# A change to a kernel

A Trainium2 kernel in Tile for eight cores. Each change is traced through the code before it is run; then its result is given, and at the end why.

## The inputs

From the reference program:

~~~python
D_MODEL = 1024
BATCH = 1
SEQ = 1024
DEPTH = 1
CTX_LEN = 256
GRID_W = 64
HEAD_DIM = 64
BRANCH_WIDTH = 512
N_BRANCH = 3
A_HEADS = 8
A_KV_HEADS = 2
WINDOW = 128
B_HEADS = 8
B_KV_HEADS = 2
C_HEADS = 4
C_DK = 128
C_DV = 128
CHUNK = 64
BLOCK = 128
D_FF = 2816
CONV_W = 3
ROPE_THETA = 10000.0
AXIS_ROPE_DIM = HEAD_DIM // 2
N_MOD = 6
EPS = 1e-6
NEG_BIG = -1e30
PROJ_SIZES = (A_HEADS * HEAD_DIM, A_KV_HEADS * HEAD_DIM, A_KV_HEADS * HEAD_DIM,
              B_HEADS * HEAD_DIM, B_KV_HEADS * HEAD_DIM, B_KV_HEADS * HEAD_DIM,
              C_HEADS * C_DK, C_HEADS * C_DK, C_HEADS * C_DK, C_HEADS * C_DV, C_HEADS * C_DV,
              N_BRANCH * D_MODEL)
PROJ_WIDTH = sum(PROJ_SIZES)
kernel_name = 'hybrid_gated_swa_axial_hgrn2_dit'
_drawn_inputs = setup_float32
def setup_float32(seed: int = 0) -> dict:
    key = jax.random.key(0)
    ks = jax.random.split(key, 22)
    nrm = lambda k, shape, s: jax.random.normal(k, shape, jnp.float32) * s
    L = DEPTH
    return {
        'x': nrm(ks[0], (BATCH, SEQ, D_MODEL), 1.0),
        'c': nrm(ks[1], (BATCH, D_MODEL), 1.0),
        'ctx': nrm(ks[2], (BATCH, CTX_LEN, D_MODEL), 1.0),
        'c_ctx': nrm(ks[3], (D_MODEL,), 1.0),
        'w_mod': nrm(ks[4], (L, D_MODEL, N_MOD * D_MODEL), 0.5 * D_MODEL ** -0.5),
        'b_mod': nrm(ks[5], (L, N_MOD * D_MODEL), 0.02),
        'norm_mix': 1.0 + nrm(ks[6], (L, D_MODEL), 0.05),
        'norm_ffn': 1.0 + nrm(ks[7], (L, D_MODEL), 0.05),
        'w_in': nrm(ks[8], (L, D_MODEL, PROJ_WIDTH), D_MODEL ** -0.5),
        'sink_a': nrm(ks[9], (L, A_HEADS), 0.5),
        'qn_b': 1.0 + nrm(ks[10], (L, HEAD_DIM), 0.05),
        'kn_b': 1.0 + nrm(ks[11], (L, HEAD_DIM), 0.05),
        'lb_fwd': nrm(ks[12], (L, C_HEADS * C_DK), 1.0),
        'lb_bwd': nrm(ks[13], (L, C_HEADS * C_DK), 1.0),
        'gn_c': 1.0 + nrm(ks[14], (L, C_DV), 0.05),
        'w_branch': nrm(ks[15], (L, N_BRANCH, BRANCH_WIDTH, D_MODEL), BRANCH_WIDTH ** -0.5),
        'w_out': nrm(ks[16], (L, D_MODEL, D_MODEL), D_MODEL ** -0.5),
        'w_up': nrm(ks[17], (L, D_MODEL, 2 * D_FF), D_MODEL ** -0.5),
        'w_dw': nrm(ks[18], (L, CONV_W, 2 * D_FF), CONV_W ** -0.5),
        'b_dw': nrm(ks[19], (L, 2 * D_FF), 0.02),
        'w_down': nrm(ks[20], (L, D_FF, D_MODEL), D_FF ** -0.5),
        'norm_final': 1.0 + nrm(ks[21], (D_MODEL,), 0.05),
    }
def setup_float32(seed=0):
    import zlib
    import numpy as np
    out = dict(_drawn_inputs(seed))
    spreads = {}
    factors = {'ctx': 4.834,
     'b_mod': 2.888,
     'norm_mix': 6.753,
     'norm_ffn': 3.6,
     'sink_a': 8.0,
     'qn_b': 8.0,
     'kn_b': 8.0,
     'gn_c': 8.0,
     'b_dw': 22.115}
    for name, (base, spread) in spreads.items():
        noise = np.random.default_rng([zlib.crc32(name.encode()), seed]).standard_normal(out[name].shape)
        drawn = base * np.exp(spread * noise) if base else spread * noise
        out[name] = jnp.asarray(drawn.astype(out[name].dtype))
    for name, factor in factors.items():
        out[name] = (out[name] * factor).astype(out[name].dtype)
    return out
def setup_inputs():
    return {k: jnp.asarray(v).astype(jnp.bfloat16) for k, v in setup_float32(0).items()}
~~~

## The kernel

This version passes the check below. Parts that the changes do not touch are left out, as marked.

~~~python
import numpy as np
import ml_dtypes
from contextlib import ExitStack
from concourse import mybir
import concourse.bass as bass
from concourse.libnrt import PhysicalAddress, logical_to_physical_core_id, get_dma_mask_from_physical
BF = mybir.dt.bfloat16
F32 = mybir.dt.float32
I32 = mybir.dt.int32
U8 = mybir.dt.uint8
AF = mybir.ActivationFunctionType
OP = mybir.AluOpType
AX = mybir.AxisListType
G8 = [list(range(8))]
EPS = 1e-6
def input_shard_spec():
    ax = ("core_a", "core_b", "hbm")
    return {"x": (None, ax, None), "ctx": (None, ax, None)}
def _tables():
    p = np.arange(128)
    ident = (p[:, None] == p[None, :]).astype(np.float32)
    anti = (p[:, None] + p[None, :] == 127).astype(np.float32)
# ... lines 23 to 26 left out
    B = 1
# ... lines 28 to 47 left out
def kernel(tc, ins, outs):
    with ExitStack() as es:
        _body(tc, ins, outs, es)
def _body(tc, ins, outs, es):
    nc = tc.nc
    T, SP = nc.tensor, nc.sync
# ... lines 54 to 57 left out
        def __init__(self, eng):
            self.eng = eng
        def __getattr__(self, n):
            f = getattr(self.eng, n)
            if n not in names:
                return f
            def g(*a, **k):
                i = f(*a, **k)
                return tc.keep_in_program_order(i) if hold[0] else i
            return g
    V, A, P = InOrder(nc.vector), InOrder(nc.scalar), InOrder(nc.gpsimd)
    act, tt, ts, stt = A.activation, V.tensor_tensor, V.tensor_scalar, V.scalar_tensor_tensor
    strict = [True]
    def pin(i):
        return tc.keep_in_program_order(i) if strict[0] else i
    def ptt(*a):
        return tc.keep_in_program_order(P.tensor_tensor(*a))
    def mm(*a, **k):
        return pin(T.matmul(*a, **k))
    def tr(*a):
        return pin(T.transpose(*a))
    def run(g, n=None):
        while n is None or n > 0:
            if next(g, 0) == 0:
                return
            n = None if n is None else n - 1
# ... lines 84 to 91 left out
    ps = es.enter_context(tc.psum_pool(name="ps", bufs=4))
    pa = es.enter_context(tc.psum_pool(name="pa", bufs=2))
    def pst(shape, dt=F32):
        return ps.tile(shape, dt, name="mm")
    def psh(shape, dt=F32):
        return pa.tile(shape, dt, name="hg")
    slots = {"KT": "s0", "Sall": "s3", "qhp": "s3", "mg": "s3", "xo": "s3", "fB": "s18", "xm": "s19", "X0": "s18", "X1": "s0", "X3": "s5",
             "E": "s19", "dSl": "s19", "Rm": "s17", "mr": "s17", "pay": "s5", "tg": "s5", "mgb": "s6", "qf": "s6",
             "mT": "s7", "kh2": "s7", "mgb1": "s8", "xmb": "s8", "gch": "s40", "dgm": "s40", "kh0": "s8", "h2T": "s9", "sc": "s9", "kls": "s11", "ch": "s11", "ob0": "s11", "ob1": "s15",
             "osend": "s12", "payc": "s12", "xhT": "s13", "vct": "s30", "kcs": "s30", "Kp": "s31", "yc": "s31", "kc": "s32", "VAl": "s32", "kl": "s15", "Sb": "s14", "gc": "s13", "xh": "s18", "cx": "s3", "junk0": "s14", "junk": "s14", "gfin": "s22",
             "qT0": "s20", "qT1": "s21", "kh1": "s22", "kh3": "s23"}
    def sb(shape, dt, name):
        return cp.tile(shape, dt, name=name, tag="t" + slots.get(name, "_" + name))
    KT = sb([128, 10, 4, 192], BF, "KT")
    VV = sb([128, 10, 4, 65], BF, "VV")
# ... lines 107 to 126 left out
    def send(i, dst, src, pat):
        kind = "rearrange" if "S f" in pat.split("->")[0] or "S e" in pat.split("->")[0] else "repeat"
        return i, dst, cc.remote_dma_broadcast_einops(dst, src, remote_sem=cc.sems[i], **{kind: pat})
    def wait(t_):
        cc.wait_inc(cc.sems[t_[0]], t_[2], acquire=[t_[1]])
    A2A, AG = "R p S f -> S p R f", "R p f -> S p R f"
    xt = sb([128, 1024], BF, "xt")
    cx = sb([32, 1024], BF, "cx")
    rows = sb([64, 128], BF, "rows")
    cbf = sb([128, 384], BF, "cbf")
    ident, anti, ones = cbf[:, 0:128], cbf[:, 128:256], cbf[:, 256:384]
    def rowload(eng, i, nm, n):
        src = ins[nm][:] if nm == "c_ctx" else ins[nm][0]
        eng.dma_start(out=rows[i:i + n], in_=src.rearrange("(a b) -> a b", b=128))
# ... lines 141 to 144 left out
    A.dma_start(out=xt[:], in_=ins["x"][0])
    P.dma_start(out=cx[:], in_=ins["ctx"][0])
    rowload(P, 0, "norm_mix", 8)
    rowload(P, 8, "norm_ffn", 8)
# ... lines 149 to 154 left out
    def wload(parts, shape=(128, 8, 512), w=None):
        w = wp.tile(list(shape), BF, name="w") if w is None else w
        for o, i in parts:
            dst = o(w)
            h = max(1, dst.shape[1] // 2)
            for lo, hi in ((0, h), (h, dst.shape[1])) if dst.shape[1] > 1 and len(parts) == 1 else ((0, dst.shape[1]),):
                ins_ = SP.dma_start(out=dst[:, lo:hi], in_=i[:, lo:hi])
                loads.append(ins_)
                if gate:
                    tc.add_manual_dep(ins_.ins, gate[0].ins.name, mybir.DependencyInfo(mybir.DependencyClass.Sync, mybir.DependencyReason.DATA), reason="halo first")
                if len(loads) > 3:
                    tc.add_manual_dep(ins_.ins, loads[-4].ins.name, mybir.DependencyInfo(mybir.DependencyClass.Sync, mybir.DependencyReason.DATA), reason="pace")
# ... lines 167 to 178 left out
    def later(out, in_):
        small.append(lambda: SP.dma_start(out=out, in_=in_))
# ... lines 181 to 189 left out
    def win(c0):
        return wload([(lambda w: w[:], w_in[:, :, c0:c0 + 512])])
# ... lines 192 to 213 left out
    def rstd_of(*a):
        h, hold[0] = hold[0], False
        r = rstd_(*a)
        hold[0] = h
        return r
    def rstd_(ss, n, name, np_=None, w=None):
        np_, w = np_ or ss.shape[0], w or ss.shape[1]
        def t_(sfx, dt=F32):
            return tp.tile([128, w], dt, name="r%d%s" % (w, sfx))[0:np_]
# ... lines 223 to 242 left out
    def rstd_sq(ss, name):
        t = sb([128, 2], F32, name)
        V.reduce_sum(t[:, 0:1], ss[:], axis=AX.X)
        act(t[:, 1:2], t[:, 0:1], AF.Sqrt, scale=1.0 / 1024, bias=epst[:])
        V.reciprocal(t[:, 0:1], t[:, 1:2])
        return t[:, 0:1]
# ... lines 249 to 255 left out
    def gather(dst, src, pat, **kw):
        pairs = [(dst, src)] if not isinstance(dst, list) else list(zip(dst, src))
        with tc.collective(replica_groups=G8, shared_outs=[d for d, _ in pairs], sems=len(pairs)) as cc:
            ns = [cc.remote_dma_broadcast_einops(d, s, remote_sem=r, **{kw.get("kind", "repeat"): pat}) for (d, s), r in zip(pairs, cc.sems)]
            for (d, s), r, n in zip(pairs, cc.sems, ns):
                cc.wait_inc(r, n, acquire=[d])
    def pms(*a):
        tc.keep_in_program_order(P.memset(*a))
# ... lines 264 to 268 left out
    E = sb([128, 8, 128], F32, "E")
# ... lines 270 to 294 left out
    ssc = sb([32, 1], F32, "ssc")
    act(junk[0:32], cx[:], AF.Square, accum_out=ssc[:])
    rx = rstd_of(ssx, 1024, "rx")
    rc = rstd_of(ssc, 1024, "rc")
    xh = sb([128, 1024], BF, "xh")
    ts(xh[:], xt[:], rx, None, OP.mult)
    ch = sb([32, 1024], BF, "ch")
    ts(ch[:], cx[:], rc, None, OP.mult)
    xp = pst([128, 8, 128], BF)
    for k in range(8):
# ... lines 305 to 316 left out
    tt(mods[:], mod_g[:].rearrange("p r (i c) -> p (r i) c", c=2), vecT[:, 16:32].unsqueeze(2).broadcast_to([128, 16, 2]), OP.add)
    s1 = sb([128, 8, 2], F32, "s1")
    stt(s1[:], mods[:, 8:16], 1.0, vecT[:, 0:8].unsqueeze(2).broadcast_to([128, 8, 2]), OP.add, OP.mult)
    hT = sb([128, 8, 160], BF, "hT")
    for k in range(8):
        ts(hT[:, k, 0:128], xhT[:, k, 0:128], s1[:, k, 0:1], mods[:, k, 0:1], OP.mult, OP.add)
        if k % 2:
            act(hT[:, k, 128:160], xhT[:, k, 128:160], AF.Identity, bias=mods[:, k, 1:2], scale=s1[:, k, 1:2])
        else:
            ts(hT[:, k, 128:160], xhT[:, k, 128:160], s1[:, k, 1:2], mods[:, k, 1:2], OP.mult, OP.add)
    zqs, qbs = {}, {}
    def qproj(br, w):
        z = pa.tile([128, 512], F32, name="acc")
        for k in range(8):
            mm(z[:], lhsT=hT[:, k, 0:128], rhs=w[:, k, :], start=k == 0, stop=k == 7)
        zqs[br] = z
    def qfin(br):
        rt = P.tensor_tensor if br == 0 else tt
        z = zqs[br]
        qn = tp.tile([128, 512], F32, name="qn", bufs=1)
# ... lines 337 to 343 left out
        qb = tp.tile([128, 8, 64], BF, name="qb", bufs=3)
# ... lines 345 to 347 left out
        a_ = tp.tile([128, 8, 64], F32, name="dg", bufs=1)
        b_ = tp.tile([128, 8, 64], F32, name="rpa", bufs=1)
        sw = src.rearrange("p h (a b) -> p h a b", b=2)[:, :, :, ::-1]
        rt(a_[:], src, tab[:, 0].unsqueeze(1).broadcast_to([128, 8, 64]), OP.mult)
        yield 1
        rt(b_[:].rearrange("p h (a b) -> p h a b", b=2), sw, tab[:, 1].rearrange("p (a b) -> p a b", b=2).unsqueeze(1).broadcast_to([128, 8, 32, 2]), OP.mult)
        yield 1
        rt(qb[:], a_[:], b_[:], OP.add)
        yield 1
    def qtrans(br, qb):
        qp = pst([64, 8, 128], BF)
        for h in range(8):
            tr(qp[:, h], qb[:, h], ident)
        act(qTs[br][0:64], qp[:], AF.Copy)
    def ssum64(src, n, np_):
        sq = tp.tile([128, 512], F32, name="sq", bufs=1)
        act(sq[0:np_, 0:n * 64], src, AF.Square)
        ss = tp.tile([128, 8], F32, name="ss8")
        V.reduce_sum(ss[0:np_, 0:n], sq[0:np_, 0:n * 64].rearrange("p (a b) -> p a b", b=64), axis=AX.X)
        return ss
    def fproj(dr, w):
        for h in range(4):
# ... lines 370 to 372 left out
            th = tp.tile([128, 160], F32, name="thf")
# ... lines 374 to 380 left out
    kvp = pa.tile([128, 512], F32, name="acc")
    for k in range(8):
        mm(kvp[:], lhsT=hT[:, k, 0:128], rhs=wkv[:, k, :], start=k == 0, stop=k == 7)
    kvc = pa.tile([128, 512], F32, name="acc")
# ... lines 385 to 396 left out
    for t_, i in ((tq, 0), (tk, 1)):
        sw = qkn[:, i].rearrange("p (a b) -> p a b", b=2)[:, :, ::-1]
        tc.keep_in_program_order(P.tensor_tensor(t_[:, 1, 0], t_[:, 0, 0], qkn[:, i], OP.mult))
        tc.keep_in_program_order(P.tensor_tensor(t_[:, 1, 1].rearrange("p (a b) -> p a b", b=2), t_[:, 0, 1].rearrange("p (a b) -> p a b", b=2), sw, OP.mult))
    for t_ in aug:
        pms(t_, 0.0)
# ... lines 403 to 406 left out
    ka = tp.tile([128, 256], F32, name="ka", bufs=1)
    act(ka[:, 0:128], kvp[:, 0:128], AF.Copy)
    sq = tp.tile([128, 512], F32, name="sq", bufs=1)
# ... lines 410 to 416 left out
    rpa = tp.tile([128, 512], F32, name="rpa", bufs=1)
    rpb = tp.tile([128, 512], F32, name="rpb", bufs=1)
# ... lines 419 to 428 left out
    kcn = tp.tile([128, 512], F32, name="qn", bufs=1)
# ... lines 430 to 433 left out
    n0 = send(0, Rf, payF, A2A)
    Kp = sb([64, 4, 192], BF, "Kp")
    kt = pst([64, 4, 128], BF)
    for i in range(4):
        tr(kt[:, i], kk[:, i], ident)
    act(Kp[:, :, 0:128], kt[:], AF.Copy)
    kt = pst([64, 8, 32], BF)
    for i in range(8):
        tr(kt[:, i], kc[:, i], ident[0:32, 0:32])
    act(Kp[:, :, 128:160], kt[:, 0:4], AF.Copy)
    act(Kp[:, :, 160:192], kt[:, 4:8], AF.Copy)
    n3 = send(3, kvdst[0], Kp[:].rearrange("p a b -> p (a b)"), AG)
    n4 = send(4, kvdst[1], Vp[:].rearrange("p a b -> p (a b)"), AG)
    qhp = sb([128, 4, 8, 64], BF, "qhp")
    fB = sb([128, 7, 8, 64], BF, "fB")
    kl = sb([128, 8, 128], BF, "kl")
    kcx = sb([128, 8, 32], BF, "kcx")
    dirv = V.snap(pid_v % 2)
# ... lines 452 to 456 left out
    def cqp():
        for h in range(4):
            z = pst([128, 128])
            for k in range(8):
                mm(z[:], lhsT=wcq[:, k, h * 128:(h + 1) * 128], rhs=hT[:, k, 0:128], start=k == 0, stop=k == 7)
            th = tp.tile([128, 160], F32, name="thf")
            act(th[:, 0:128], z[:], AF.Tanh, scale=0.5)
            stt(pqv[:, 2 * h, 0:128], th[:, 0:128], 1.0, z[:], OP.add, OP.mult)
            V.tensor_copy(pqv[:, 2 * h + 1, 0:128], pqv[:, 2 * h, 0:128][:, ::-1])
    def ci1():
        z = pst([128, 512])
        for k in range(8):
            mm(z[:], lhsT=hT[:, k, 0:128], rhs=wci[:, k, :], start=k == 0, stop=k == 7)
        act(pay2[:, :, 0, 128:256], z[:].rearrange("p (h e) -> p h e", h=4), AF.Copy, scale=0.5)
    def ci2():
        z = pst([128, 512])
        mm(z[:], lhsT=anti, rhs=pay2[:, :, 0, 128:256], start=True, stop=True)
        act(pay2[:, :, 1, 128:256], z[:].rearrange("p (h e) -> p h e", h=4), AF.Copy)
        ns[1] = send(1, Rqv32, payQV, A2A)
    def ci3():
        z2 = pst([128, 512])
        for k in range(8):
            mm(z2[0:32], lhsT=hT[:, k, 128:160], rhs=wci[:, k, :], start=k == 0, stop=k == 7)
        act(payc2[:, :, 0], z2[0:32].rearrange("p (h e) -> p h e", h=4), AF.Copy, scale=0.5)
    def ci4():
        z2 = pst([128, 512])
        mm(z2[0:32], lhsT=anti[0:32, 96:128], rhs=payc2[:, :, 0], start=True, stop=True)
        act(payc2[:, :, 1], z2[0:32].rearrange("p (h e) -> p h e", h=4), AF.Copy)
        ns[2] = send(2, Rc[:], payc[:], A2A)
    kx, zl, S0s = {}, {}, []
    def lv(li):
        B = 1 << (li - 1)
        nb = 128 // (2 * B)
        v5 = lambda t_: t_.rearrange("p s (b h t) -> p s b h t", b=nb, h=2)
        return B, nb, v5, v5(Fl), v5(E[:])
    def f_init():
        wait(n0)
        ts(E[:], Fl, -1.0, 1.0, OP.mult, OP.add)
        act(kl[:], Fl, AF.Copy, scale=-1.0, bias=1.0)
    def f_k(li, on_pool=False):
        B, nb, v5, f5, k5 = lv(li)
        if B == 1:
            kx[li] = kl[:]
        else:
            kx[li] = kh[li % 4][:]
# ... lines 502 to 508 left out
    def f_f(li):
        B, nb, v5, f5, k5 = lv(li)
        if nb > 1:
            tt(f5[:, :, :, 1], f5[:, :, :, 1], f5[:, :, :, 0, B - 1:B].broadcast_to([128, 8, nb, B]), OP.mult)
        else:
            tt(f5[:, :, 0, 1], f5[:, :, 0, 1], f5[:, :, 0, 0, B - 1:B].broadcast_to([128, 8, B]), OP.mult)
    def q_lv(li):
        B, nb, v5, f5, k5 = lv(li)
        pk = lambda t_: t_.rearrange("p s (b t) -> p s b t", b=nb)
        tt(pk(qhp[:, li % 4]), v5(qv)[:, :, :, 1], pk(fB[:, li - 1]), OP.mult)
    def s_lv(li):
        kx_, qx = (kl[:], qv) if li == 0 else (kx[li], qhp[:, li % 4])
        if li < 6:
            n = 16 if li else 32
# ... lines 523 to 550 left out
    def sc_diag():
        for b in range(4):
            c = slice(32 * b, 32 * b + 32)
            P.tensor_copy(sc[c, :, c], sct[c])
# ... lines 555 to 557 left out
    def k_last():
        act(kh[0][:], E[:], AF.Copy)
    def q_last():
        P.tensor_tensor(qf[:], qv, Fl, OP.mult)
    def k_tr():
        kp_ = pst([128, 8, 128], BF)
        for s in range(8):
            tr(kp_[:, s], kh[0][:, s], ident)
        act(kls[:], kp_[:], AF.Copy)
    def d_s():
        for hf in range(2):
            z = pst([128, 4, 128])
            for s in range(4):
                mm(z[:, s], lhsT=kls[:, hf * 4 + s], rhs=vv[:, hf * 4 + s], start=True, stop=True)
            V.tensor_copy(dSl[:, hf * 4:hf * 4 + 4], z[:])
# ... lines 573 to 603 left out
    Sb = sb([128, 8, 128], BF, "Sb")
    def scan():
        V.tensor_copy(Sall[:, bass.ds(order[0], 1)], S0s[0][:].unsqueeze(1))
        for i in range(7):
            d, d1 = order[i], order[i + 1]
            stt(Sall[:, bass.ds(d1, 1)].rearrange("p a b -> p (a b)"), Sall[:, bass.ds(d, 1)].rearrange("p a b -> p (a b)"),
                Fl[:, bass.ds(d, 1), 127:128].rearrange("p a b -> p (a b)"), dSl[:, bass.ds(d, 1)].rearrange("p a b -> p (a b)"), OP.mult, OP.add)
        act(Sb[:, 0:4], Sall[:, 0:4], AF.Copy)
        V.tensor_copy(Sb[:, 4:8], Sall[:, 4:8])
    def o_out():
        for hf in range(2):
            z = pst([128, 4, 128])
            for s in range(4):
                sl = hf * 4 + s
                mm(z[:, s], lhsT=sc[:, sl], rhs=vv[:, sl], start=True, stop=False)
                mm(z[:, s], lhsT=qf[:, sl], rhs=Sb[:, sl], start=False, stop=True)
            act(osend[:, hf * 4:hf * 4 + 4], z[:], AF.Copy)
# ... lines 621 to 624 left out
    def attn_k():
        P.tensor_copy(kcl[0:64], KT[0:64, 1:9, :, 128:160].rearrange("p r a b -> p a r b"))
        P.tensor_copy(vct[:], KT[0:64, 1:9, :, 160:192].rearrange("p r a b -> p a r b"))
    def attn_v():
        vps = pst([128, 2, 4, 64], BF)
        for j in range(2):
            for i in range(4):
                tr(vps[:, j, i], vct[:, i, 4 * j:4 * j + 4].rearrange("p a b -> p (a b)"), ident[0:64, 0:64])
        act(Vc[:, :, :, 0:64], vps[:], AF.Copy)
    pv = V.snap(pid_v + 0)
    def attn_l():
        for g in range(2):
            V.tensor_copy(KAl[0:64, g], KT[0:64, bass.ds(pv, 3), g, 0:128])
        V.tensor_copy(VAl[:], VV[:, bass.ds(pv, 3), 0:2, :])
# ... lines 639 to 674 left out
    def x_gen(br, g):
# ... lines 676 to 684 left out
        y = pa.tile([128, 4, 65], F32, name="acc")
# ... lines 686 to 693 left out
        def scores(c):
            kx, vx, mk = chunks[c]
            z = pst([128, 4, 128])
            mm(z[:], lhsT=kx, rhs=qT[:, 4 * g:4 * g + 4], start=True, stop=mk is None)
            if mk is not None:
                mm(z[:], lhsT=mk, rhs=ident.unsqueeze(1).broadcast_to([128, 4, 128]), start=False, stop=True)
            pt = tp.tile([128, 4, 128], BF, name="pt", bufs=3)
            act(pt[:], z[:], AF.Exp)
            zs.append(pt)
# ... lines 703 to 708 left out
            for i in range(4):
                mm(y[:, i], lhsT=zs[c][:, i], rhs=chunks[c][1], start=(c == 0 and i == 0), stop=(c == n - 1 and i == 3), skip_group_check=True)
        den = tp.tile([128, 4], F32, name="den")
        if br == 0:
            tt(den[:], y[:, :, 64], esk[:, 4 * g:4 * g + 4], OP.add)
        else:
            V.tensor_copy(den[:], y[:, :, 64])
        rin = tp.tile([128, 4], F32, name="rin")
        V.reciprocal(rin[:], den[:])
        tt(yall[br][:, g * 256:(g + 1) * 256].rearrange("p (h d) -> p h d", h=4), y[:, :, 0:64], rin[:].unsqueeze(2).broadcast_to([128, 4, 64]), OP.mult)
    gc = sb([128, 512], F32, "gc")
    tg = sb([128, 6, 512], BF, "tg")
    gch = sb([128, 128], F32, "gch")
    tc.keep_in_program_order(P.tensor_scalar(gch[:], gnr[:], 0.5, None, OP.mult))
    def gates():
        for n_, i in enumerate((-1, 4, 5, 2, 3, 0, 1)):
            w = wcg if i < 0 else wgt[i]
            z = pa.tile([128, 512], F32, name="acc") if n_ < 3 else pst([128, 512])
            for k in range(8):
                mm(z[:], lhsT=hT[:, k, 0:128], rhs=w[:, k, :], start=k == 0, stop=k == 7)
                if k == 3:
                    yield 1
            if i >= 0:
                act(tg[:, i], z[:], AF.Tanh, scale=0.5)
            else:
                th = tp.tile([128, 512], F32, name="sq", bufs=1)
                act(th[:], z[:], AF.Tanh, scale=0.5)
                stt(gc[:], th[:], 1.0, z[:], OP.add, OP.mult)
                gcv = gc[:].rearrange("p (h e) -> p h e", h=4)
                P.tensor_tensor(gcv, gcv, gch[:].unsqueeze(1).broadcast_to([128, 4, 128]), OP.mult)
            yield 1
    mod2 = sb([128, 32], F32, "mod2")
    s4 = sb([128, 8], F32, "s4")
    mod_s2 = sb([128, 4], F32, "mod_s2")
    dwT = sb([128, 4, 44], F32, "dwT")
    def mod_a():
        mp = pst([128, 4])
        for i in range(4):
            for k in range(8):
                mm(mp[:, i:i + 1], lhsT=wm25[:, k, i * 128:(i + 1) * 128], rhs=scT[:, 0, k:k + 1], start=k == 0, stop=k == 7)
        V.tensor_copy(mod_s2[:], mp[:])
        ns[6] = send(6, mod_g2[:], mod_s2[:], AG)
    def mod_b():
        tt(mod2[:], mod_g2[:].rearrange("p a b -> p (a b)"), vecT[:, 32:64], OP.add)
        stt(s4[:], mod2[:, 16:24], 1.0, vecT[:, 8:16], OP.add, OP.mult)
    def ffn_v():
        for i in range(2):
            z = pst([128, 88], BF)
            tr(z[:], dwr[i][:], ident[0:88, 0:88])
            act(dwT[:, 2 * i:2 * i + 2].rearrange("p a b -> p (a b)"), z[:], AF.Copy)
        P.tensor_scalar(dwT[:, :, 0:22], dwT[:, :, 0:22], 0.5, None, OP.mult)
    mrs = []
    def rows_():
        mr = sb([128, 1536], F32, "mr")
        mrs.append(mr)
        m2b = mr[:, 1024:1536].bitcast(BF)
        for name, col0, scale in ((0, 0, 0.5), (1, 24, 1.0)):
            dg = tp.tile([128, 8, 128], BF, name="dg", bufs=1)
            P.tensor_tensor(dg[:], ident.unsqueeze(1).broadcast_to([128, 8, 128]), mod2[:, col0:col0 + 8].unsqueeze(2).broadcast_to([128, 8, 128]), OP.mult)
            yield 1
            for j in range(2):
                z = pst([128, 512])
                mm(z[:], lhsT=ones, rhs=dg[:, 4 * j:4 * j + 4].rearrange("p a b -> p (a b)"), start=True, stop=True)
                act((mr if name else m2b)[:, j * 512:(j + 1) * 512], z[:], AF.Copy, scale=scale)
            yield 1
    wbr, wout = [], []
    wupv = ins["w_up"][0].rearrange("(k p) n -> p k n", p=128)
    wdv = ins["w_down"][0].rearrange("(k p) d -> p k d", p=128)
    fw = {}
    def ffw(nm, n_, w=None):
        if (nm, n_) not in fw:
            if nm == "U":
                fw[nm, n_] = wload([(lambda w: w[:, :, 0:256], wupv[:, :, n_ * 256:n_ * 256 + 256]),
                                    (lambda w: w[:, :, 256:512], wupv[:, :, 2816 + n_ * 256:2816 + n_ * 256 + 256])], (128, 8, 512), w)
            else:
                m = min(4, 22 - 4 * n_)
                fw[nm, n_] = wload([(lambda w: w[:, 0:m, :], wdv[:, 4 * n_:4 * n_ + m, :])], (128, 4, 1024), w)
        return fw[nm, n_]
    def wx(i):
        if i == 0:
            ffw("U", 0, sb([128, 8, 512], BF, "X0"))
        elif i == 1:
            for n_ in (("D", 0), ("U", 1), ("U", 2)):
                ffw(*n_)
        elif i == 2:
            x1 = sb([128, 2, 4096], BF, "X1")
            ffw("D", 1, x1[:, 0].rearrange("p (a b) -> p a b", a=4))
            ffw("U", 3, x1[:, 1].rearrange("p (a b) -> p a b", a=8))
        elif i == 3:
            ffw("U", 4)
        elif i == 4:
            ffw("D", 2)
        elif i == 5:
            ffw("U", 5, sb([128, 8, 512], BF, "X3"))
    def wl():
        for n in (2, 1, 0):
            wbr.append(wload([(lambda w: w[:], ins["w_branch"][0, n].rearrange("(k p) d -> p k d", p=128))], (128, 4, 1024)))
        wo = ins["w_out"][0].rearrange("(k p) d -> p k d", p=128)
        for j in range(2):
            wout.append(wload([(lambda w: w[:], wo[:, 4 * j:4 * j + 4, :])], (128, 4, 1024)))
    yc = sb([128, 512], BF, "yc")
    def yc_():
        zo = pst([128, 512])
        ov = orecv[:].rearrange("p (h d) e -> p h d e", d=2)
        mm(zo[:].rearrange("p (h e) -> p h e", h=4), lhsT=ident, rhs=ov[:, :, 0], start=True, stop=False)
        mm(zo[:].rearrange("p (h e) -> p h e", h=4), lhsT=anti, rhs=ov[:, :, 1], start=False, stop=True)
        osq = tp.tile([128, 512], F32, name="sq", bufs=1)
        act(osq[:], zo[:], AF.Square)
        sso = sb([128, 4], F32, "sso")
        V.reduce_sum(sso[:], osq[:].rearrange("p (h e) -> p h e", h=4), axis=AX.X)
        yg = tp.tile([128, 512], F32, name="rpa", bufs=1)
        tt(yg[:], zo[:], gc[:], OP.mult)
        ro = rstd_of(sso, 128, "ro")
        yield 1
        tt(yc[:].rearrange("p (h e) -> p h e", h=4), yg[:].rearrange("p (h e) -> p h e", h=4), ro.unsqueeze(2).broadcast_to([128, 4, 128]), OP.mult)
    mg = sb([128, 1024], F32, "mg")
    mgb1 = sb([128, 1024], BF, "mgb1")
    mgb = sb([128, 1024], BF, "mgb")
    def scale_out(i):
        w = wout[i // 2][:, 2 * (i % 2):2 * (i % 2) + 2]
        m2b = mrs[0][:, 1024:1536].bitcast(BF)
        tt(w, w, m2b.unsqueeze(1).broadcast_to([128, 2, 1024]), OP.mult)
    def merge(i, n, y):
        yp = pst([128, 4, 128], BF)
        for k in range(4):
            tr(yp[:, k], y[:, k * 128:(k + 1) * 128], ident)
        yT = tp.tile([128, 4, 128], BF, name="yT")
        act(yT[:], yp[:], AF.Copy)
        yield 1
        for j in range(2):
            z = pst([128, 512])
            for k in range(4):
                mm(z[:], lhsT=yT[:, k], rhs=wbr[i][:, k, j * 512:(j + 1) * 512], start=k == 0, stop=k == 3)
            sl = slice(j * 512, (j + 1) * 512)
            if i == 0:
                stt(mg[:, sl], tg[:, 2 * n + j], 1.0, z[:], OP.add, OP.mult)
            else:
                tmp = tp.tile([128, 512], F32, name="rpb", bufs=1)
                stt(tmp[:], tg[:, 2 * n + j], 1.0, z[:], OP.add, OP.mult)
                P.tensor_tensor(mgb1[:, sl], mg[:, sl], tmp[:], OP.add)
            yield 1
    zout = []
    def warm(n, z):
        for _ in range(n):
            mm(z[:, 0:512], lhsT=ident, rhs=xt[:, 0:512], start=True, stop=True)
    def merge_a():
        zz = [psh([128, 512]) for _ in range(2)]
        yTs = []
        for h in range(2):
            yp = (pa.tile([128, 2, 128], BF, name="acc") if h else pst([128, 2, 128], BF))
            for k in range(2):
                tr(yp[:, k], yall[0][:, (2 * h + k) * 128:(2 * h + k + 1) * 128], ident)
            yT = tp.tile([128, 2, 128], BF, name="yT")
            act(yT[:], yp[:], AF.Copy)
            if h == 0:
                yield 1
                act(warmq[:, 0:1], epst[:], AF.Sqrt)
            else:
                mts = [pst([128, 4, 128]) for _ in range(2)]
                for i in range(8):
                    mm(mts[i // 4][:, i % 4], lhsT=mgb1[:, i * 128:(i + 1) * 128], rhs=ident, start=i % 4 == 0, stop=False, skip_group_check=True)
                zout.extend(mts + [pst([128, 512]), pst([128, 256])])
                for j in range(2):
                    mm(zout[2 + j][:], lhsT=ident, rhs=xt[:, (0, 512)[j]:(512, 768)[j]], start=True, stop=False)
            for j in range(2):
                for k in range(2):
                    mm(zz[j][:], lhsT=yT[:, k], rhs=wbr[2][:, 2 * h + k, j * 512:(j + 1) * 512], start=h + k == 0, stop=h + k == 2)
                if h == 1:
                    sl = slice(j * 512, (j + 1) * 512)
                    stt(mgb[:, sl], tg[:, j], 1.0, zz[j][:], OP.add, OP.mult)
            yield 1
    mk = {}
    def lazy(nm):
        mk_ = {"s0": lambda: s_gen(1, 0), "s1": lambda: s_gen(1, 1), "s2": lambda: s_gen(0, 0), "s3": lambda: s_gen(0, 1),
               "x0": lambda: x_gen(1, 0), "x1": lambda: x_gen(1, 1), "x2": lambda: x_gen(0, 0), "x3": lambda: x_gen(0, 1),
               "cx": ctx_gen, "g": gates, "yc": yc_, "rw": rows_, "m0": lambda: merge(0, 2, yc), "m1": lambda: merge(1, 1, yall[1]), "m2": merge_a}
        if nm in mk_ and nm not in mk:
            mk[nm] = mk_[nm]()
        return mk.get(nm)
    def osnd():
        wait(send(7, orecv[:], osend[:], "R p S f -> S p R f"))
    def step(t_):
        nm = t_.split(":")[0]
        ar = int(t_.split(":")[1]) if ":" in t_ else None
        if lazy(nm) is not None:
            run(mk[nm], ar or 1)
        elif nm in ("K", "Kp"):
            f_k(ar, nm == "Kp")
        elif nm == "QP":
            qproj(ar, (waq, wbq)[ar])
            mk["q%d" % ar] = qfin(ar)
        elif nm == "QT":
            qtrans(ar, qbs[ar])
        elif nm == "W":
            wait({0: n0, 3: n3, 4: n4}.get(ar) or ns[ar])
        else:
            f_ = {"cq": cqp, "c1": ci1, "c2": ci2, "c3": ci3, "c4": ci4, "F0": f_init, "F": f_f, "Q": q_lv, "L": s_lv, "E": e_lv, "dg": sc_diag, "kl": k_last,
                  "ql": q_last, "kt": k_tr, "dS": d_s, "scan": scan, "o": o_out, "osnd": osnd, "ak": attn_k, "av": attn_v, "al": attn_l,
                  "sw": scale_out, "ma": mod_a, "mb": mod_b, "fv": ffn_v, "wl": wl, "wx": wx}[nm]
            f_() if ar is None else f_(ar)
    seq = """QP:1 cq q1 F0 K:1 c1 F:1 q1 c2 q1:3 W:3 W:4 ak c3 K:2 F:2 QT:1 c4 QP:0 K:3 q0 F:3 W:1 W:2 s0 Kp:4 Q:1 L:0 Q:2 L:1 E:0 F:4 s0 g Kp:5 L:2 E:1 Q:3 g s0 L:3 E:2 F:5 Kp:6 Q:4 g s0 L:4 E:3 F:6 K:7 Q:5 g s0 L:5 E:4 F:7 kl cx ql q0:3 Q:6 g s0 L:6 E:5 Q:7 wx:0 g s0 L:7 s0 av E:6 E:7 s0:9 kt g s1 x0 s1 x0 g dg s1 x0 dS s1 x0 g cx s1 x0 QT:0 s1 x0 cx s1 x0 s1:9 scan x0 g x0 ma al x0 g s2 x0 s2 o osnd x0 g x0:9 x1 s2 x1 s2 x1 g s2 x1 s2:9 x1 s3 g:2 wl wx:1 x1 s3 x1 W:6 mb s3 x1 s3 rw x1 yc s3:9 x1 rw x1 rw yc x1 fv rw x1 x2 x1:9 sw:0 wx:2 m0 x2 sw:1 m0 x2 m0 wx:3 sw:2 x2 m1 x2 sw:3 m1 x2:9 x3 m1 wx:4 x3 m2 x3 x3:9 m2:9 wx:5"""
    for t_ in seq.split():
        step(t_)
    m5r = mrs[0][:, 0:1024]
    gfin = sb([128, 1024], BF, "gfin")
    A.dma_start(out=gfin[:], in_=ins["norm_final"][:].unsqueeze(0).broadcast_to([128, 1024]))
    junk = sb([128, 1024], BF, "junk")
    mT = sb([128, 8, 128], BF, "mT")
    xm = sb([128, 1024], F32, "xm")
    ssm = sb([128, 4], F32, "ssm")
    mts = zout[0:2]
    zq = [zout[2], zout[3], psh([128, 256])]
    cols = [slice(0, 512), slice(512, 768), slice(768, 1024)]
    wz = pa.tile([128, 512], F32, name="acc")
    mm(zq[2][:], lhsT=ident, rhs=xt[:, cols[2]], start=True, stop=False)
    warm(1, wz)
    for h in range(2):
        for k in range(4):
            mm(mts[h][:, k], lhsT=mgb[:, (4 * h + k) * 128:(4 * h + k + 1) * 128], rhs=ident, start=False, stop=k == 3, skip_group_check=True)
        act(mT[:, 4 * h:4 * h + 4], mts[h][:], AF.Copy)
    warm(1, wz)
    xmb = sb([128, 1024], BF, "xmb")
    for j, c in enumerate(cols):
        for k in range(8):
            mm(zq[j][:], lhsT=mT[:, k], rhs=wout[k // 4][:, k % 4, c], start=False, stop=k == 7)
        if j == 0:
            V.tensor_copy(xm[:, c], zq[0][:])
            act(junk[:, c], xm[:, c], AF.Square, accum_out=ssm[:, 0:1])
            V.tensor_copy(xmb[:, c], xm[:, c])
        else:
            act(junk[:, c], zq[j][:], AF.Square, accum_out=ssm[:, j:j + 1])
            if j == 1:
                V.tensor_copy(xmb[:, c], zq[j][:])
    warm(5, wz)
    rmt = sb([128, 2], F32, "rm")
    V.reduce_sum(rmt[:, 0:1], ssm[:, 0:3], axis=AX.X)
    V.tensor_copy(xmb[:, cols[2]], zq[2][:])
    act(rmt[:, 1:2], rmt[:, 0:1], AF.Sqrt, scale=1.0 / 1024, bias=epst[:])
    act(warmq[:, 0:1], epst[:], AF.Tanh)
    V.reciprocal(rmt[:, 0:1], rmt[:, 1:2])
    dgm = sb([128, 128], BF, "dgm")
    ts(dgm[:], ident, rmt[:, 0:1], None, OP.mult)
    h2T = sb([128, 8, 130], BF, "h2T")
    zh = pst([128, 8, 2])
    for k in range(8):
        mm(zh[:, k], lhsT=xmb[:, k * 128:(k + 1) * 128], rhs=dgm[:, 0:128:127], start=True, stop=True)
    hps = [pst([128, 4, 128]) for _ in range(2)]
    for k in range(8):
        mm(hps[k // 4][:, k % 4], lhsT=xmb[:, k * 128:(k + 1) * 128], rhs=dgm[:], start=True, stop=True)
    hal_s = sb([128, 2, 8], BF, "hal_s")
    zt = sb([128, 8, 2], F32, "zt")
    tt(zt[:], zh[:], s4[:].unsqueeze(2).broadcast_to([128, 8, 2]), OP.mult)
    tt(hal_s[:].rearrange("p c k -> p k c"), zt[:], mod2[:, 8:16].unsqueeze(2).broadcast_to([128, 8, 2]), OP.add)
    wait(send(8, hald, hal_s[:].rearrange("p a b -> p (a b)"), AG))
    gate.append(cc.last_trigger)
    for k in range(4):
        ts(h2T[:, k + 4, 1:129], hps[1][:, k], s4[:, k + 4:k + 5], mod2[:, 12 + k:13 + k], OP.mult, OP.add)
        act(h2T[:, k, 1:129], hps[0][:, k], AF.Identity, bias=mod2[:, 8 + k:9 + k], scale=s4[:, k:k + 1])
    for j in (1, 2):
        act(xm[:, cols[j]], zq[j][:], AF.Copy)
    warm(5, wz)
    ces.close()
    pv2 = V.snap(pid_v + 2)
    V.tensor_copy(h2T[:, :, 0], hal[:, bass.ds(pv, 1), 1].rearrange("p a b -> p (a b)"))
    V.tensor_copy(h2T[:, :, 129], hal[:, bass.ds(pv2, 1), 0].rearrange("p a b -> p (a b)"))
    dn = [pa.tile([128, 512], F32, name="acc") for _ in range(2)]
    st = {}
    def up(i):
        wu = ffw("U", i // 2)
        if i % 4 == 0:
            ffw("D", i // 4)
        us = [psh([128, 130]), pst([128, 130])]
        if i:
            mid(i - 1)
        cv = tp.tile([128, 2, 128], F32, name="pt", bufs=3)
        cv2 = tp.tile([128, 2, 128], F32, name="qb", bufs=3)
        for a in (1, 0):
            for k in range(8):
                mm(us[a][:], lhsT=wu[:, k, a * 256 + (i % 2) * 128:a * 256 + (i % 2) * 128 + 128], rhs=h2T[:, k, :], start=k == 0, stop=k == 7)
        for a in (1, 0):
            c = a * 22 + i
            act(cv[:, a], us[a][:, 1:129], AF.Identity, bias=dwT[:, 3, c:c + 1], scale=dwT[:, 1, c:c + 1])
            stt(cv2[:, a], us[a][:, 0:128], dwT[:, 0, c:c + 1], cv[:, a], OP.mult, OP.add)
            stt(cv[:, a], us[a][:, 2:130], dwT[:, 2, c:c + 1], cv2[:, a], OP.mult, OP.add)
        st[i] = cv
        tg_ = tp.tile([128, 128], F32, name="tgf", bufs=3)
        act(tg_[:], cv[:, 1], AF.Tanh, scale=0.5)
        st[i] = (cv, tg_)
    def mid(i):
        cv, tg_ = st[i]
        sg = tp.tile([128, 128], F32, name="sgf", bufs=3)
        stt(sg[:], tg_[:], 1.0, cv[:, 1], OP.add, OP.mult)
        ab = tp.tile([128, 128], BF, name="ab", bufs=3)
        (P.tensor_tensor if i < 21 else tt)(ab[:], sg[:], cv[:, 0], OP.mult)
        st[i] = ab
    def down(i):
        for j in range(2):
            mm(dn[j][:], lhsT=st[i][:], rhs=fw["D", i // 4][:, i % 4, j * 512:(j + 1) * 512], start=i == 0, stop=i == 21)
    for i in range(22):
        up(i)
        if 2 <= i < 20:
            down(i - 2)
    act(warmq[:, 1:2], epst[:], AF.Sqrt)
    down(18)
    down(19)
    mid(21)
    pieces = [slice(0, 256), slice(256, 512), slice(512, 1024)]
    evs = [wp.tile([128, 4, 1024], BF, name="w") for _ in range(2)]
    fcc = es.enter_context(tc.collective(replica_groups=G8, shared_outs=[e[:] for e in evs], sems=6))
    pieces = [slice(0, 256), slice(256, 512), slice(512, 1024)]
    parts = [(par, pieces[j], j, slice(0, pieces[j].stop - pieces[j].start)) for par, j in ((1, 0), (1, 1), (0, 0), (1, 2), (0, 1), (0, 2))]
    down(20)
    down(21)
    hold[0] = strict[0] = False
    xo = sb([128, 1024], F32, "xo")
    xg = sb([128, 256], F32, "xg")
    sso2 = sb([128, 4], F32, "sso2")
    q4 = [slice(q * 256, q * 256 + 256) for q in range(4)]
    hold[0] = True
    for q in range(4):
        tt(xo[:, q4[q]], dn[q // 2][:, (q % 2) * 256:(q % 2) * 256 + 256], m5r[:, q4[q]], OP.mult)
        if q < 2:
            P.tensor_tensor(xo[:, q4[q]], xo[:, q4[q]], xm[:, q4[q]], OP.add)
        else:
            tt(xo[:, q4[q]], xo[:, q4[q]], xm[:, q4[q]], OP.add)
    P.tensor_tensor(xg[:], xo[:, q4[1]], gfin[:, q4[1]], OP.mult)
    for q in (0, 2, 1):
        act(junk[:, q4[q]], xo[:, q4[q]], AF.Square, accum_out=sso2[:, q:q + 1])
    stt(junk[:, q4[3]], xo[:, q4[3]], 1.0, xo[:, q4[3]], OP.mult, OP.mult, accum_out=sso2[:, 3:4])
    rf = rstd_sq(sso2, "rf")
    ob = [sb([128, p_.stop - p_.start], BF, "ob%d" % j) for j, p_ in enumerate(pieces)]
    stt(ob[0][:], xo[:, q4[0]], rf, gfin[:, q4[0]], OP.mult, OP.mult)
    act(ob[1][:], xg[:], AF.Copy, scale=rf)
    stt(ob[2][:], xo[:, 512:1024], rf, gfin[:, 512:1024], OP.mult, OP.mult)
    hold[0] = False
    ov = outs[0][0].rearrange("(r p) d -> p r d", p=128)
    for arm in tc.SwitchCoreId([mybir.EngineType.Pool, mybir.EngineType.SP], n=512):
        rank = arm.logical % 8
        root = PhysicalAddress.from_phys(logical_to_physical_core_id(arm.logical - rank, arm.node_id_4), node_id=arm.node_id_4)
        core = [logical_to_physical_core_id(arm.logical - rank + r_, arm.node_id_4) for r_ in range(8)]
        mask = [get_dma_mask_from_physical(c, core[0]) for c in core]
        if rank:
            for i, (par, cols, j, part) in enumerate(parts):
                if par == rank % 2:
                    fcc.remote_dma(evs[par][:, rank // 2, cols], ob[j][:, part], remote_sem=fcc.sems[i], pid=root.pnc, routing_id=root.rid,
                                   dma_engine_mask=mask[rank])
        else:
            fcc.wait_entry_barrier(synchronizes=[])
            for j, p_ in enumerate(pieces):
                SP.dma_start(out=ov[:, 0, p_], in_=ob[j][:])
            for i, (par, cols, j, part) in enumerate(parts):
                lo = 1 - par
                got = evs[par][:, lo:4, cols]
                fcc.wait_inc(fcc.sems[i], sum(m.bit_count() for m in mask[2 * lo + par::2]), acquire=[got])
                SP.dma_start(out=ov[:, 2 * lo + par::2, cols], in_=got)
~~~

## The check

Each version is built for the chip and then run in the instruction-level simulator with its race detector on. The run must end, and the outputs must be finite and agree with the reference within bounds. A version can fail by a data race, a semaphore race, a deadlock, NaN or inf, wrong values, a read of memory that it has not written, or a refusal by the build. The simulator fills memory that was never written with NaN and refuses most reads of bytes that still belong to an earlier tile. Tile gives a tile its slot at its first write; tiles of one tag take their slots in the order in which the code first writes them, while other ready work may be reordered; a deadlock over slots is found when the kernel is built.

## Change 1, to the kernel above

~~~diff
--- before.py
+++ after.py
@@ -906,7 +906,7 @@
                   "ql": q_last, "kt": k_tr, "dS": d_s, "scan": scan, "o": o_out, "osnd": osnd, "ak": attn_k, "av": attn_v, "al": attn_l,
                   "sw": scale_out, "ma": mod_a, "mb": mod_b, "fv": ffn_v, "wl": wl, "wx": wx}[nm]
             f_() if ar is None else f_(ar)
-    seq = """QP:1 cq q1 F0 K:1 c1 F:1 q1 c2 q1:3 W:3 W:4 ak c3 K:2 F:2 QT:1 c4 QP:0 K:3 q0 F:3 W:1 W:2 s0 Kp:4 Q:1 L:0 Q:2 L:1 E:0 F:4 s0 g Kp:5 L:2 E:1 Q:3 g s0 L:3 E:2 F:5 Kp:6 Q:4 g s0 L:4 E:3 F:6 K:7 Q:5 g s0 L:5 E:4 F:7 kl cx ql q0:3 Q:6 g s0 L:6 E:5 Q:7 wx:0 g s0 L:7 s0 av E:6 E:7 s0:9 kt g s1 x0 s1 x0 g dg s1 x0 dS s1 x0 g cx s1 x0 QT:0 s1 x0 cx s1 x0 s1:9 scan x0 g x0 ma al x0 g s2 x0 s2 o osnd x0 g x0:9 x1 s2 x1 s2 x1 g s2 x1 s2:9 x1 s3 g:2 wl wx:1 x1 s3 x1 W:6 mb s3 x1 s3 rw x1 yc s3:9 x1 rw x1 rw yc x1 fv rw x1 x2 x1:9 sw:0 wx:2 m0 x2 sw:1 m0 x2 m0 wx:3 sw:2 x2 m1 x2 sw:3 m1 x2:9 x3 m1 wx:4 x3 m2 x3 x3:9 m2:9 wx:5"""
+    seq = """QP:1 cq q1 F0 K:1 c1 F:1 q1 c2 q1:3 W:3 W:4 ak c3 K:2 F:2 K:3 QT:1 c4 QP:0 q0 F:3 W:1 Q:1 L:0 L:1 W:2 F:4 s0 Kp:4 E:0 Q:2 s0 g Kp:5 L:2 E:1 Q:3 g s0 L:3 E:2 F:5 Kp:6 Q:4 g s0 L:4 E:3 F:6 K:7 Q:5 g s0 L:5 E:4 F:7 q0:3 kl cx L:6 ql Q:6 g s0 E:5 Q:7 wx:0 g s0 L:7 s0 av E:6 s0:9 kt g s1 E:7 x0 g x0 s1 dg s1 x0 dS s1 x0 g al x0 cx s1 x0 QT:0 s1 s1 x0 cx s1:9 x0 ma x0 g scan x0 g s2 x0 s2 o osnd x0 x0:9 g x1 s2 x1 s2 x1 g s2 x1 s2:9 x1 s3 g:2 s3 wl wx:1 x1 x1 W:6 mb s3 x1 s3 rw x1 yc s3:9 x1 rw x1 rw yc x1 fv rw x1 x2 x1:9 m0 x2 sw:0 wx:2 m0 x2 sw:1 wx:3 sw:2 m0 x2 m1 x2 sw:3 m1 x2:9 x3 m2 x3 m1 wx:4 m2:9 wx:5 x3 x3:9"""
     for t_ in seq.split():
         step(t_)
     m5r = mrs[0][:, 0:1024]
~~~

### Trace

1. The single hunk replaces `seq`; no shape or index inside a function changes. Moves seen:
 - `K:3` goes before `QT:1`; `W:2` goes after `L:1`.
 - `F:4` goes ahead of `Kp:4` (Fl, fB, E, kh[0]); `E:0` and `Q:2` go later.
 - `L:6` goes ahead of `Q:6` (qhp plane 2).
 - `E:7`, `al`, `ma` and `scan` shift (score PSUM, KAl/VAl, semaphore 6, Sall).
 - `m0` and `sw` are re-interleaved.
 - At the end, `m2:9 wx:5` goes ahead of `x3 x3:9` (yall[0], PSUM tags "mm", "hg", "acc", weight slots).

2. `K:3` sooner: it runs after `F:2` and before `F:3`, as before. `W:2` later: the first printed user of the context payload is not visible (ctx_gen is left out), but `cx` stays behind `W:2`. `W:1` still precedes `Q:1` and `L:0`, which read `qv`. These close.

3. Plane reuse in qhp and kh: `Q:5` overwrites plane 1 after `L:1`, `Q:6` plane 2 after `L:2`, `Q:7` plane 3 after `L:3`. `K:7` rewrites kh[3] after `L:3`, `Kp:6` rewrites kh[2] after `L:2`. No plane is overwritten too soon.

4. Does `L:6` have its query? `s_lv` takes `(kx[li], qhp[:, li % 4])`, so li = 6 takes plane 2. Its writer is `q_lv(6)`, `tt(pk(qhp[:, li % 4]), ...)`, and the string now reads `L:6 ql Q:6`. Plane 2 still holds level 2 from `Q:2`. The bytes are written and finite, so the level 6 scores are wrong values rather than an unwritten read.

5. `F:4` before `Kp:4`: `f_f(4)` has B = 8, nb = 8 and multiplies the second halves of Fl in place. `q_lv(4)` reads `fB[:, 3]`, and `f_f` writes no fB. The saving lines of `f_k` are left out, though a level saved after `F:4` would hold products over the whole 16-block. This is a second probable value fault, resting on an unseen line.

6. `al` and `ma` sooner: `attn_l` reads KT and VV, which `W:3` and `W:4` acquired long before. `mod_a` sends on semaphore 6 and `W:6` still follows. `cx` occurs three times before `scan`, as before. `m0` and `m1` keep three steps each, and all four `sw` precede the tail. These close.

7. What does `m2:9` take? `merge_a` yields twice for h = 0 and then runs h = 1. One `m2` goes first, so `m2:9` runs all the rest. At h = 1 it writes `mts`, two `pst` tiles, and `zout.extend(mts + [pst([128, 512]), pst([128, 256])])`, two more. `pst` uses tag "mm" in pool `ps` with `bufs=4`. All four slots then belong to tiles that the tail still uses.

8. When are they released? `mts` is last read by `act(mT[...], mts[h][:], AF.Copy)`, behind the tail's mgb matmuls. `zout[2]` and `zout[3]` wait for the `wout` matmuls and their readers. All of this is written after the whole of `seq`.

9. Does x3 need an "mm" slot after that? In the new order x3 takes two steps before `m2:9`, with `x3 x3:9` behind it. Each `scores(c)` does `z = pst([128, 4, 128])` and two pinned matmuls. The chunk loop is partly left out, but `attn_l` copies three local blocks per group and context keys come on top, so more than two chunks are likely. `pt` has three buffers, which also limits how much can be issued ahead. Some scores very probably remain.

10. Can the scheduler step around it? `mm` is `pin(T.matmul(...))`, and `strict[0]` stays True until after `down(21)`. The x3 score matmul therefore precedes the tail's `mts` matmuls on TensorE. It waits for a slot freed only by those later matmuls, and first writes of one tag also go in code order. This is a closed cycle. Formerly `x3:9` ended before `m2:9`, so the four slots were taken with no score left to come.

11. In the same place, h = 1 transposes `yall[0]` columns 256 to 511, which x3 writes only in its closing `tt(yall[br]...)`. That would read bytes that nothing has written yet and that hold the NaN fill, but it is met only if the build succeeds.

12. Weighing: the slot cycle of steps 7 to 10 is found at build, ahead of the early read of step 11 and the stale plane of step 4. Its weak point is the unseen chunk loop. Even without the cycle the version would fail in the run. The forecast is a deadlock over the "mm" slots.

Verdict before the run: it deadlocks (chance of passing: 2 in 100).

### Result

The version deadlocked.

~~~text
concourse.bass_interp.DeadlockException: Deadlock detected!
Tile mm_1817 (needed by I-1818, InstMatmult from kernel.py::76) is waiting for a slot of tag 'mm' (without tag= or offset=, a tile's tag is its name) of pool 'ps' (bufs=4); all of that tag's slots are held by mm_1794, mm_1795, mm_1804, mm_1805.
If the tiles on a line above must be live at the same time, raise bufs= for their tag or give some of them another tag.
Core 0, ins I-1819, InstMatmult from kernel.py::76 deadlocked waiting for instruction I-1818, InstMatmult from kernel.py::76 to start in instruction I-1819
Core 0, ins I-1821, InstActivation from kernel.py::65 deadlocked waiting for instruction I-1819, InstMatmult from kernel.py::76 to complete in instruction I-1821
Core 0, ins I-1822, InstMatmult from kernel.py::76 deadlocked waiting for instruction I-1819, InstMatmult from kernel.py::76 to start in instruction I-1822
Core 0, ins I-1827, InstMatmult from kernel.py::76 deadlocked waiting for instruction I-1825, InstMatmult from concourse/ke
~~~

## Trying a fix

Steps 7 to 10: mm_1794, mm_1795, mm_1804 and mm_1805 are the four tiles of `m2:9`; mm_1817, needed by I-1818, is a later x3 score. `x3 x3:9` must precede `m2:9`. Steps 4 and 5 also need `Q:6` before `L:6` and, likely, `Kp:4` before `F:4`.

~~~diff
--- before.py
+++ after.py
@@ -907,5 +907,5 @@
                   "sw": scale_out, "ma": mod_a, "mb": mod_b, "fv": ffn_v, "wl": wl, "wx": wx}[nm]
             f_() if ar is None else f_(ar)
-    seq = """QP:1 cq q1 F0 K:1 c1 F:1 q1 c2 q1:3 W:3 W:4 ak c3 K:2 F:2 K:3 QT:1 c4 QP:0 q0 F:3 W:1 Q:1 L:0 L:1 W:2 F:4 s0 Kp:4 E:0 Q:2 s0 g Kp:5 L:2 E:1 Q:3 g s0 L:3 E:2 F:5 Kp:6 Q:4 g s0 L:4 E:3 F:6 K:7 Q:5 g s0 L:5 E:4 F:7 q0:3 kl cx L:6 ql Q:6 g s0 E:5 Q:7 wx:0 g s0 L:7 s0 av E:6 s0:9 kt g s1 E:7 x0 g x0 s1 dg s1 x0 dS s1 x0 g al x0 cx s1 x0 QT:0 s1 s1 x0 cx s1:9 x0 ma x0 g scan x0 g s2 x0 s2 o osnd x0 x0:9 g x1 s2 x1 s2 x1 g s2 x1 s2:9 x1 s3 g:2 s3 wl wx:1 x1 x1 W:6 mb s3 x1 s3 rw x1 yc s3:9 x1 rw x1 rw yc x1 fv rw x1 x2 x1:9 m0 x2 sw:0 wx:2 m0 x2 sw:1 wx:3 sw:2 m0 x2 m1 x2 sw:3 m1 x2:9 x3 m2 x3 m1 wx:4 m2:9 wx:5 x3 x3:9"""
+    seq = """QP:1 cq q1 F0 K:1 c1 F:1 q1 c2 q1:3 W:3 W:4 ak c3 K:2 F:2 K:3 QT:1 c4 QP:0 q0 F:3 W:1 Q:1 L:0 L:1 W:2 s0 Kp:4 E:0 F:4 Q:2 s0 g Kp:5 L:2 E:1 Q:3 g s0 L:3 E:2 F:5 Kp:6 Q:4 g s0 L:4 E:3 F:6 K:7 Q:5 g s0 L:5 E:4 F:7 q0:3 kl cx ql Q:6 L:6 g s0 E:5 Q:7 wx:0 g s0 L:7 s0 av E:6 s0:9 kt g s1 E:7 x0 g x0 s1 dg s1 x0 dS s1 x0 g al x0 cx s1 x0 QT:0 s1 s1 x0 cx s1:9 x0 ma x0 g scan x0 g s2 x0 s2 o osnd x0 x0:9 g x1 s2 x1 s2 x1 g s2 x1 s2:9 x1 s3 g:2 s3 wl wx:1 x1 x1 W:6 mb s3 x1 s3 rw x1 yc s3:9 x1 rw x1 rw yc x1 fv rw x1 x2 x1:9 m0 x2 sw:0 wx:2 m0 x2 sw:1 wx:3 sw:2 m0 x2 m1 x2 sw:3 m1 x2:9 x3 m2 x3 m1 wx:4 x3 x3:9 m2:9 wx:5"""
     for t_ in seq.split():
         step(t_)
~~~

With `x3:9` ahead of `m2:9`, no score is left to want an "mm" slot once `zout` holds four, and `yall[0]` is complete before its second half is transposed. `Q:6 L:6` gives level 6 its query. But F:5 is the open point: `Kp:5` stands ahead of it and `Kp:6` after it, so the level order holds. What remains is a value or race fault inside the left-out lines of `e_lv`, `ctx_gen` or `f_k`, which the deadlock may have hidden. Chance of passing: 80 in 100.

The patched version passed the check.

The run confirms that the build completes and the outputs agree, though not on a chip. `x3 x3:9 m2:9` cures the slot cycle and gives up only that part of the change. The hunk also moves `F:4` behind `Kp:4 E:0` and `L:6` behind `Q:6`, so no run tested any of the three moves alone. The `Kp:4` before `F:4` move rests on left-out lines of `f_k`, as the try's "likely" says; `Q:6 L:6` rests on printed lines.

## Why change 1 failed

The deciding rule comes from the message: a tile waits while all slots of its tag are held. The code's `tc.keep_in_program_order` turns that wait into a cycle, since the tail matmuls that lead to a release cannot pass the pinned score matmul.

Before the change, `x3:9` stood ahead of `m2:9`, so every score had its "mm" tile before `merge_a` took the four that live into the tail.

On a chip. The build stops while the instructions are being ordered, so no program exists and nothing reaches a chip.

The trace in hindsight. The forecast was right, and steps 7, 8 and 10 decided it.

One detail of step 9 is false: `scores` issues its second matmul only under `if mk is not None`, so not every call makes two pinned matmuls. The forecast does not turn on it.

Step 9 rested on the omitted chunk loop; the message settles that a matmul still needed an "mm" tile. Step 5 leaned on omitted lines of `f_k`, and step 2 on `ctx_gen`.

Step 4's stale plane (`L:6 ql Q:6`) is plain in the code but was hidden by the deadlock; the patched version has `Q:6 L:6`. It also has `Kp:4` before `F:4`, so step 5's doubt is absent there, though its effect remains unseen. Step 11's early read of `yall[0]` was not reached in a run either; the patched version completes `x3:9` first.

To carry over. When a schedule string is reordered, count the slots of each PSUM tag that a generator keeps live past its end, and, where they fill the tag's `bufs`, check that no pinned instruction needing a further tile of that tag stands ahead, on its engine, of an instruction that their release depends on.
